# Two-layer encoder: differential and windowed attention, gMLP, FFN, gated embeddings

A Trainium2 kernel in Tile, and a series of changes to it. Each change is traced through the code, then its result is given.

The outer loop runs two layers over 1024 tokens held as eight 128-row tiles, and Python generators interleave differential attention, windowed attention, the projections and the output mixing. Most fp32 matmuls use a high and a low F32R half of each operand with three products accumulated in PSUM, and the FFN input uses seven block products per pair of 128-column blocks. SBUF tiles share slots by tag with the counts in `BUFS`, while `pick` hands out the eight PSUM banks by age and keeps held banks back. VectorE and ScalarE evacuate PSUM, GpSimd computes the powers, and the differential query and key projections, residuals and FFN activations pass through DRAM tiles. The semaphores come from tracked reads and writes, and a tile's slot is released after all its accessors.

## The inputs

The reference program's inputs, by name, type and shape:

~~~text
x: float32 [1, 1024, 1024]
p: float32 [2, 1, 1024, 256]
g_pre_mix: float32 [2, 1024]
w_in: float32 [2, 1024, 2304]
lam_q1: float32 [2, 32]
lam_k1: float32 [2, 32]
lam_q2: float32 [2, 32]
lam_k2: float32 [2, 32]
g_diff_sub: float32 [2, 64]
gmlp_ln_g: float32 [2, 256]
gmlp_ln_b: float32 [2, 256]
w_spatial: float32 [2, 4, 128, 128]
b_spatial: float32 [2, 4, 128]
swa_sinks: float32 [2, 6]
w_out: float32 [2, 1024, 1024]
g_post_mix: float32 [2, 1024]
g_pre_ffn: float32 [2, 1024]
w_ffn_in: float32 [2, 1024, 5632]
w_ffn_out: float32 [2, 2816, 1024]
g_post_ffn: float32 [2, 1024]
w_ple_up: float32 [2, 256, 1024]
w_ple_gate: float32 [2, 1024, 1024]
g_ple_gate: float32 [2, 1024]
g_ple_post: float32 [2, 1024]
~~~

## The kernel

This version passes the check below.

~~~python
import math
from contextlib import ExitStack
import numpy as np
import concourse.bass as bass
import concourse.tile as tile
from concourse import mybir
from concourse.masks import make_identity
from concourse._compat import with_exitstack
F32 = mybir.dt.float32
F32R = mybir.dt.float32r
F16 = mybir.dt.float16
BF16 = mybir.dt.bfloat16
I32 = mybir.dt.int32
AF = mybir.ActivationFunctionType
ALU = mybir.AluOpType
AX = mybir.AxisListType
P = 128
DM = 1024
S = 1024
NT = S // P
KT = DM // P
DEPTH = 2
HD = 64
DH = 6
SH = 6
GROUPS = 4
DFF = 2816
ND = DFF // P
PLE = 256
EPS = 1e-6
BIG = 1e32
HUGE = 3.0e38
C_AQ, C_AK, C_AV, C_BU, C_BV, C_CQ, C_CK, C_CV = 0, 384, 768, 1152, 1408, 1664, 2048, 2176
SLOPES = [float(np.exp2(np.float32(-8.0) * np.float32(k) / np.float32(12.0))) for k in range(1, 13)]
SWA_SLOPES, DIFF_SLOPES = SLOPES[:SH], SLOPES[SH:]
SCORE_BANKS = (0, 2)
PROJ_BANKS = (5, 6, 7)
AV_BANKS = (6, 7)
PT_BANKS = (4, 5)
FILL = "q03RrQ21"
FILL_FIRST = 5
STACK_AT = {11: (2,), 20: (3, 4, 5)}
WIDE_P = set(range(2, 28, 3)) | set(range(28, 38))
MIX_LAG = 3
GAINS_AT = 44
WO_AT = 37
BUFS = {"W": 6, "F": 2, "raw": 2, "A": 7, "P": 4, "PT": 3, "G": 2, "O": 3, "lay": 1}
@with_exitstack
def encoder_kernel(
    ctx: ExitStack,
    tc: tile.TileContext,
    x, p, g_pre_mix, w_in, lam_q1, lam_k1, lam_q2, lam_k2, g_diff_sub,
    gmlp_ln_g, gmlp_ln_b, w_spatial, b_spatial, swa_sinks, w_out, g_post_mix,
    g_pre_ffn, w_ffn_in, w_ffn_out, g_post_ffn, w_ple_up, w_ple_gate,
    g_ple_gate, g_ple_post, out,
):
    nc = tc.nc
    sb = ctx.enter_context(tc.tile_pool(name="sb", bufs=1))
    psp = ctx.enter_context(tc.tile_pool(name="ps", bufs=1, space=bass.MemoryType.PSUM))
    drp = ctx.enter_context(tc.tile_pool(name="dr", bufs=1, space=bass.MemoryType.DRAM))
    uid = [0]
    def nm(s):
        uid[0] += 1
        return f"{s}_{uid[0]}"
    def new(tag, shape, dt=F32):
        return sb.tile(shape, dt, tag=tag, name=nm(tag), bufs=BUFS[tag])
    def stat(k):
        if spos[0] + k > 256:
            spos[0] = 0
        spos[0] += k
        return stats[:, spos[0] - k : spos[0]]
    banks = psp.tile([P, 8, 512], F32, name="banks")
    stamp, held = list(range(8)), set()
    def pick(starts, width, hold):
        ok = [i for i in starts if not held & set(range(i, i + width))]
        i = min(ok, key=lambda j: max(stamp[j : j + width]))
        for j in range(i, i + width):
            stamp[j] = max(stamp) + 1
            if hold:
                held.add(j)
        return i
    def pbank2(hold=False):
        i = pick(SCORE_BANKS, 2, hold)
        return banks[:, i : i + 2]
    def pbank(among=range(4, 8), hold=False):
        i = pick(among, 1, hold)
        b = banks[:, i]
        bank_of[id(b)] = (i, b)
        return b
    bank_of = {}
    def pfree(b):
        i = bank_of[id(b)][0]
        held.discard(i)
        stamp[i] = max(stamp) + 1
    def region(dt=F32):
        return new("A", [P, 4, 1024], dt)
    def rows_regions():
        a = [region(), region()]
        def row(t):
            return a[t // 4][:, t % 4]
        row.a = a
        return row
    def x_regions():
        x = [[region(F32R) for _ in range(2)] for _ in range(2)]
        return x, lambda t: (x[t // 4][0][:, t % 4], x[t // 4][1][:, t % 4])
    stats = sb.tile([P, 256], F32, name="stats")
    spos = [0]
    ident = sb.tile([P, P], F32, name="ident")
    make_identity(nc, ident)
    neghalf = sb.tile([P, 8], F32, name="neghalf")
    nc.vector.memset(neghalf, -0.5)
    dist = sb.tile([P, 1920], F16, name="dist")
    wtab = sb.tile([P, 384], BF16, name="wtab")
    qscale = sb.tile([P, 8], F32, name="qscale")
    for j in range(3):
        for g in range(2):
            rows = slice(64 * g, 64 * g + 64)
            nc.vector.memset(qscale[rows, j : j + 1], -(32.0 ** -0.5) / DIFF_SLOPES[2 * j + g])
            nc.vector.memset(qscale[rows, 4 + j : 5 + j], -(64.0 ** -0.5) / SWA_SLOPES[j + 3 * g])
    x1_d = [[drp.tile([P, DM], F32, name=f"x1_{l}_{t}") for t in range(NT)] for l in range(DEPTH)]
    x3_d = [[drp.tile([P, DM], F32, name=f"x3_{l}_{t}") for t in range(NT)] for l in range(DEPTH - 1)]
    e_d = [[drp.tile([P, DM], F32, name=f"e_{l}_{t}") for t in range(NT)] for l in range(DEPTH)]
    f_d = [[drp.tile([P, 2, 512], F32, name=f"f_{l}_{d}") for d in range(ND)] for l in range(DEPTH)]
    pre_d = [[drp.tile([P, 2, S], F32, name=f"pre_{l}_{b}") for b in range(6)] for l in range(DEPTH)]
    def x_src(l, t):
        return x[0, t * P : (t + 1) * P, :] if l == 0 else x3_d[l - 1][t]
    def split(hi, lo, src, eng):
        nc.scalar.activation(hi, src, AF.Copy)
        eng.tensor_tensor(lo, src, hi.bitcast(F32), op=ALU.subtract)
    def pair(tag):
        if tag in "WF":
            w = new(tag, [P, 2, 1024], F32R)
            return w[:, 0], w[:, 1]
        return new(tag, [P, 1024], F32R), new(tag, [P, 1024], F32R)
    def unit(tag, pieces, eng=nc.vector, r=None, w=None):
        r = new("raw", [P, 1024]) if r is None else r
        for view, src in pieces(r):
            nc.sync.dma_start(view, src)
        w = pair(tag) if w is None else w
        split(w[0], w[1], r, eng)
        return w
    def cols_unit(tag, w, c0, eng=nc.vector):
        return unit(tag, lambda r: [(r.rearrange("p (k c) -> p k c", c=P),
                                     w[:, c0 : c0 + P].rearrange("(k p) c -> p k c", p=P))], eng)
    def rows_unit(tag, w, k, eng=nc.vector, r=None, to=None):
        return unit(tag, lambda r: [(r, w[k * P : (k + 1) * P, :])], eng, r, to)
    def rstd(ss, k, n):
        v = stat(k)
        nc.vector.tensor_scalar(v, ss, 1.0 / n, EPS, op0=ALU.mult, op1=ALU.add)
        r = stat(k)
        nc.gpsimd.tensor_tensor(r, v, neghalf[:, :k], op=ALU.pow)
        return r
    def norm(dst, src, junk, g):
        ss = stat(1)
        nc.scalar.activation(junk, src, AF.Square, accum_out=ss)
        r = rstd(ss, 1, DM)
        nc.vector.scalar_tensor_tensor(dst, src, r, g, op0=ALU.mult, op1=ALU.mult)
    def transposes(src, hf):
        pt = pbank()
        for j in range(4):
            c = (hf * 4 + j) * P
            nc.tensor.transpose(pt[:, j * P : (j + 1) * P], src[:, c : c + P], ident)
        return pt
    def to_X(src, dst):
        for hf in range(2):
            pt = transposes(src, hf)
            hi = dst[0][:, hf * 512 : (hf + 1) * 512]
            nc.scalar.activation(hi, pt, AF.Copy)
            nc.vector.tensor_tensor(dst[1][:, hf * 512 : (hf + 1) * 512], pt, hi.bitcast(F32), op=ALU.subtract)
    def gain(tag, g, l, t=None):
        t = new(tag, [P, DM]) if t is None else t
        nc.sync.dma_start(t, g[l : l + 1, :].to_broadcast([P, DM]))
        return t
    def rows_step(ps, x, units, k, halves=(0, 1)):
        for a, b in ((0, 0), (0, 1), (1, 0)):
            for hf in halves:
                nc.tensor.matmul(ps[:, hf], x[a][:, k * P : (k + 1) * P], units[k][b][:, hf * 512 : (hf + 1) * 512],
                                 start=(k == 0 and a == 0 and b == 0), stop=(k == len(units) - 1 and a == 1))
    def rows_mm(units, x):
        done = {}
        def get(t):
            if t not in done:
                done[t] = pbank2()
                for k in range(len(units)):
                    rows_step(done[t], x(t), units, k)
            return done[t]
        return get
    def cols_mm(po, w, half):
        for k in range(KT):
            for a, b in ((0, 0), (0, 1), (1, 0)):
                nc.tensor.matmul(po, w[a][:, k * P : (k + 1) * P],
                                 X[half][b][:, :, k * P : (k + 1) * P],
                                 start=(k == 0 and a == 0 and b == 0), stop=(k == KT - 1 and a == 1))
    def ple_prep(l, tags):
        pT = [pair("P") for _ in range(2)]
        for hf in range(2):
            pr = new(tags[hf], [P, 4, PLE])
            nc.sync.dma_start(pr, p[l, 0, hf * 512 : (hf + 1) * 512, :].rearrange("(t p) c -> p t c", p=P))
            for k in range(2):
                pp = pbank()
                for t in range(4):
                    nc.tensor.transpose(pp[:, t * P : (t + 1) * P], pr[:, t, k * P : (k + 1) * P], ident)
                hi = pT[k][0][:, hf * 512 : (hf + 1) * 512]
                nc.scalar.activation(hi, pp, AF.Copy)
                nc.vector.tensor_tensor(pT[k][1][:, hf * 512 : (hf + 1) * 512], pp, hi.bitcast(F32),
                                        op=ALU.subtract)
        wr = region(F32R)
        wup = [rows_unit(None, w_ple_up[l], k, r=T(6 + k) if l == 0 else None, to=(wr[:, 2 * k], wr[:, 2 * k + 1]))
               for k in range(2)]
        return wup, pT
    def ple_up(l, t, wup, pT, tag):
        ev = new(tag, [P, 2, 512])
        for hf in range(2):
            pe = pbank()
            for k in range(2):
                for a, b in ((0, 0), (0, 1), (1, 0)):
                    nc.tensor.matmul(pe, pT[k][a][:, t * P : (t + 1) * P], wup[k][b][:, hf * 512 : (hf + 1) * 512],
                                     start=(k == 0 and a == 0 and b == 0), stop=(k == 1 and a == 1))
            nc.scalar.activation(ev[:, hf], pe, AF.Copy)
        nc.sync.dma_start(e_d[l][t], ev)
    def load_wb(l, k):
        win = w_in[l]
        rows = slice(k * P, (k + 1) * P)
        return unit("W" if k < 6 else "F", lambda r: [
            (r[:, 0:384], win[rows, C_AV : C_AV + 384]),
            (r[:, 384:512], win[rows, C_CV : C_CV + 128]),
            (r[:, 512:1024], win[rows, C_BU : C_BU + 512])])
    T = rows_regions()
    X, xt = x_regions()
    up = ple_prep(0, "FF")
    gm = gain("G", g_pre_mix, 0)
    wb = []
    for t in range(NT):
        nc.sync.dma_start(T(t), x_src(0, t))
        norm(T(t), T(t), new("PT", [P, DM], BF16), gm)
        to_X(T(t), xt(t))
        ple_up(0, t, *up, "G")
        wb.append(load_wb(0, t))
    for c in range(2):
        ti = new("P", [P, 1024], I32)
        nc.gpsimd.iota(ti[:, :960], pattern=[[-1, 960]], base=896 - 960 * c, channel_multiplier=1)
        nc.scalar.activation(dist[:, 960 * c : 960 * c + 960], ti[:, :960], AF.Abs)
    tw = new("P", [P, 1024])
    nc.vector.tensor_copy(tw[:, :384], dist[:, 768:1152])
    nc.gpsimd.affine_select(out=tw[:, :384], in_=tw[:, :384], pattern=[[-1, 384]], compare_op=ALU.is_ge,
                            fill=BIG, base=256, channel_multiplier=1)
    nc.gpsimd.affine_select(out=tw[:, :384], in_=tw[:, :384], pattern=[[1, 384]], compare_op=ALU.is_ge,
                            fill=BIG, base=0, channel_multiplier=-1)
    nc.vector.tensor_copy(wtab, tw[:, :384])
    for l in range(DEPTH):
        lam_init = 0.8 - 0.6 * math.exp(-0.3 * l)
        win = w_in[l]
        lay = sb.tile([P, 288], F32, tag="lay", name=nm("lay"), bufs=BUFS["lay"])
        gsub = lay[:, 0:64]
        sinks, nsink = lay[:, 64:70], lay[:, 72:78]
        bsp = lay[:, 80:84]
        nlam = lay[:, 84:85]
        lams = lay[:, 96:224].rearrange("p (a b) -> p a b", b=32)
        nc.sync.dma_start(gsub, g_diff_sub[l : l + 1, :].to_broadcast([P, 64]))
        nc.sync.dma_start(sinks, swa_sinks[l : l + 1, :].to_broadcast([P, 6]))
        nc.sync.dma_start(bsp, b_spatial[l].rearrange("g t -> t g"))
        for i, a in enumerate((lam_q1, lam_q2, lam_k1, lam_k2)):
            nc.sync.dma_start(lams[:, i], a[l : l + 1, :].to_broadcast([P, 32]))
        nc.vector.tensor_scalar(gsub, gsub, 1.0 - lam_init, None, op0=ALU.mult)
        nc.vector.tensor_scalar(nsink, sinks, -1.0, None, op0=ALU.mult)
        lp, le = lay[:, 224:288].rearrange("p (a b) -> p a b", b=32), lay[:, 88:90]
        nc.vector.tensor_tensor(lp, lams[:, 0:2], lams[:, 2:4], op=ALU.mult)
        nc.vector.tensor_reduce(le, lp, axis=AX.X, op=ALU.add)
        nc.scalar.activation(le, le, AF.Exp)
        nc.vector.tensor_tensor(nlam, le[:, 1:2], le[:, 0:1], op=ALU.subtract)
        nc.vector.tensor_scalar(nlam, nlam, -lam_init, None, op0=ALU.add)
        mixp = new("P", [P, 1024])
        wsT, lng, lnb = mixp[:, 0:512], mixp[:, 512:768], mixp[:, 768:1024]
        wsr = new("raw", [P, 1024])
        nc.sync.dma_start(wsr[:, :512].rearrange("t (g s) -> t g s", s=P), w_spatial[l].rearrange("g t s -> t g s"))
        nc.sync.dma_start(lng, gmlp_ln_g[l : l + 1, :].to_broadcast([P, 256]))
        nc.sync.dma_start(lnb, gmlp_ln_b[l : l + 1, :].to_broadcast([P, 256]))
        pw = pbank()
        for g in range(GROUPS):
            nc.tensor.transpose(pw[:, g * P : (g + 1) * P], wsr[:, g * P : (g + 1) * P], ident)
        nc.scalar.activation(wsT, pw, AF.Copy)
        wb = wb if l == 0 else []
        while len(wb) < KT:
            wb.append(load_wb(l, len(wb)))
        bmm = rows_mm(wb, xt)
        V = region()
        def vt(t, c0, n):
            c0 += (t % 2) * 512
            return V[:, t // 2, c0 : c0 + n]
        for t in range(NT):
            ps = bmm(t)
            nc.scalar.activation(vt(t, 0, 512), ps[:, 0], AF.Copy)
            nc.scalar.activation(T(t)[:, 384:640], ps[:, 1, 0:256], AF.Copy)
            bs, mv = stat(6), stat(2)
            nc.vector.bn_stats(bs, ps[:, 1, 256:512])
            nc.vector.bn_aggr(mv, bs)
            r = rstd_var(nc, stat, neghalf, mv[:, 1:2])
            vn = T(t)[:, 640:896]
            nc.vector.tensor_scalar(vn, ps[:, 1, 256:512], mv[:, 0:1], r, op0=ALU.subtract, op1=ALU.mult)
            nc.vector.tensor_tensor(vn, vn, lng, op=ALU.mult)
            nc.vector.tensor_tensor(vn, vn, lnb, op=ALU.add)
        def proj_qk(j, qk, tag):
            w = cols_unit(tag, win, (C_AQ, C_AK)[qk] + j * P)
            for hf in range(2):
                ps = pbank(PROJ_BANKS)
                cols_mm(ps, w, hf)
                st = new("G", [P, 2, 512], F32R)
                hi, lo = st[:, 0], st[:, 1]
                if qk == 0:
                    sc = qscale[:, j : j + 1]
                    nc.scalar.activation(hi, ps, AF.Copy, scale=sc)
                    nc.vector.scalar_tensor_tensor(lo, ps, sc, hi.bitcast(F32), op0=ALU.mult, op1=ALU.subtract)
                else:
                    nc.scalar.activation(hi, ps, AF.Copy)
                    nc.vector.tensor_tensor(lo, ps, hi.bitcast(F32), op=ALU.subtract)
                nc.sync.dma_start(pre_d[l][2 * j + qk][:, :, hf * 512 : (hf + 1) * 512], st.bitcast(F32))
                yield
        def c_view(t, b):
            return T(t)[:, 640 + P * b : 768 + P * b]
        ck = []
        def proj_c(b):
            if b < 3:
                def pieces(r):
                    rv = r.rearrange("p (k c) -> p k c", c=P)
                    return [(rv[:, :, 64 * g : 64 * g + 64],
                             win[:, C_CQ + 64 * (b + 3 * g) : C_CQ + 64 * (b + 3 * g) + 64]
                             .rearrange("(k p) c -> p k c", p=P)) for g in range(2)]
                w = unit("F", pieces, nc.vector)
            else:
                w = cols_unit("F", win, C_CK)
            for hf in range(2):
                ps = pbank(PROJ_BANKS)
                cols_mm(ps, w, hf)
                if b < 3:
                    nc.scalar.activation(T.a[hf][:, :, 640 + P * b : 768 + P * b],
                                         ps.rearrange("p (t c) -> p t c", c=P),
                                         AF.Copy, scale=qscale[:, 4 + b : 5 + b])
                else:
                    if hf == 0:
                        ck.append(new("W", [P, 2, S])[:, 0])
                    nc.scalar.activation(ck[0][:, hf * 512 : (hf + 1) * 512], ps, AF.Copy)
                yield
        def swa(t, b):
            k0, k1 = max(0, t - 1), min(NT, t + 2)
            nk = k1 - k0
            off = (k0 - t + 1) * P
            n = nk * P
            nmx, ssum = stat(2), stat(2)
            pr = new("G", [P, 2, 512])
            sc2 = pbank2()
            for g in range(2):
                h = b + 3 * g
                sc = sc2[:, g]
                rows = slice(64 * g, 64 * g + 64)
                nc.tensor.matmul(sc[:, :n], c_view(t, b)[rows], ck[0][rows, k0 * P : k1 * P],
                                 start=True, stop=True)
            for g in range(2):
                h = b + 3 * g
                sc = sc2[:, g]
                pg = pr[:, g, :n]
                nc.vector.tensor_tensor_reduce(pg, sc[:, :n], wtab[:, off : off + n], SWA_SLOPES[h],
                                               nsink[:, h : h + 1], ALU.add, ALU.min, nmx[:, g : g + 1])
                nc.scalar.activation(pg, pg, AF.Exp, bias=nmx[:, g : g + 1], scale=-1.0, accum_out=ssum[:, g : g + 1])
            es = stat(2)
            nc.vector.tensor_tensor(es, nmx, sinks[:, b : b + 4 : 3], op=ALU.add)
            nc.scalar.activation(es, es, AF.Exp)
            yield
            po = pbank(AV_BANKS, hold=True)
            for g in range(2):
                pt = pbank(PT_BANKS)
                for j in range(nk):
                    nc.tensor.transpose(pt[:, j * P : (j + 1) * P], pr[:, g, j * P : (j + 1) * P], ident)
                pT_ = new("PT", [P, 512])
                nc.scalar.activation(pT_[:, :n], pt[:, :n], AF.Copy)
                for j in range(nk):
                    nc.tensor.matmul(po[64 * g : 64 * g + 64, 0:P],
                                     vt(k0 + j, 384 + 64 * g, 64), pT_[:, j * P : (j + 1) * P],
                                     start=(j == 0), stop=(j == nk - 1))
            nc.vector.tensor_tensor(ssum, ssum, es, op=ALU.add)
            rd = stat(2)
            nc.vector.reciprocal(rd, ssum)
            oT = new("O", [P, P])
            nc.scalar.activation(oT, po[:, 0:P], AF.Copy)
            pb = po[:, 256:384]
            nc.tensor.transpose(pb, oT, ident)
            nc.vector.tensor_tensor(c_view(t, b).rearrange("p (g d) -> p g d", g=2), pb.rearrange("p (g d) -> p g d", g=2),
                                    rd.unsqueeze(2).to_broadcast([P, 2, 64]), op=ALU.mult)
            pfree(po)
            yield
        late = []
        def stack(h, c):
            if h >= 4:
                if c == 0:
                    late.append(region(F32R))
                dst = late[-1][:, 2 * c : 2 * c + 2]
            else:
                dst = new("W", [P, 2, S], F32R)
            b0 = (h % 2) * 64 + c * 32
            for qk in range(2):
                base = pre_d[l][2 * (h // 2) + qk][b0 : b0 + 32]
                for i2 in range(2):
                    src = bass.AP(base.tensor, base.offset + (0 if qk == 0 else S * i2),
                                  [[S if qk == 0 else 0, 2], [2 * S, 32], [1, S]])
                    nc.sync.dma_start(dst[64 * i2 : 64 * i2 + 64, qk].bitcast(F32), src)
            return dst
        def diff(h, t, slots, i):
            nmx, s = stat(2), stat(2)
            if i not in WIDE_P:
                pr = [new("P", [P, 1024]) for _ in range(2)]
            else:
                pw = new("W", [P, 2, 1024])
                pr = [pw[:, 0], pw[:, 1]]
            for c in range(2):
                sc = pbank2()
                for hf in range(2):
                    nc.tensor.matmul(sc[:, hf], slots[c][:, 0, t * P : (t + 1) * P],
                                     slots[c][:, 1, hf * 512 : (hf + 1) * 512], start=True, stop=True)
                pc = pr[c]
                nc.vector.tensor_tensor_reduce(pc, sc.rearrange("p a b -> p (a b)"),
                                               dist[:, 896 - 128 * t : 1920 - 128 * t], DIFF_SLOPES[h], HUGE,
                                               ALU.add, ALU.min, nmx[:, c : c + 1])
                nc.scalar.activation(pc, pc, AF.Exp, bias=nmx[:, c : c + 1], scale=-1.0, accum_out=s[:, c : c + 1])
            yield
            r = stat(2)
            nc.vector.reciprocal(r, s)
            cc = stat(1)
            nc.vector.tensor_scalar(cc, r[:, 1:2], s[:, 0:1], nlam, op0=ALU.mult, op1=ALU.mult)
            if i % 2:
                nc.gpsimd.tensor_scalar(pr[1], pr[1], cc, 1.0, op0=ALU.mult, op1=ALU.mult)
                nc.gpsimd.tensor_tensor(pr[0], pr[0], pr[1], op=ALU.add)
            else:
                nc.vector.scalar_tensor_tensor(pr[0], pr[1], cc, pr[0], op0=ALU.mult, op1=ALU.add)
            po = pbank(AV_BANKS, hold=True)
            for hf in range(2):
                pt = pbank(PT_BANKS)
                for j in range(4):
                    c0 = (hf * 4 + j) * P
                    nc.tensor.transpose(pt[:, j * P : (j + 1) * P], pr[0][:, c0 : c0 + P], ident)
                pT_ = new("PT", [P, 512])
                nc.scalar.activation(pT_, pt, AF.Copy)
                for j in range(4):
                    kt = hf * 4 + j
                    col = slice(64 * (kt % 2), 64 * (kt % 2) + 64)
                    nc.tensor.matmul(po[col, 0:P], vt(kt, 64 * h, 64), pT_[:, j * P : (j + 1) * P],
                                     start=(kt < 2), stop=(kt >= NT - 2))
            oT = new("O", [P, P])
            (nc.scalar.copy if i > 40 else nc.vector.tensor_copy)(oT, po[:, 0:P])
            pb = po[:, 256:384]
            nc.tensor.transpose(pb, oT, ident)
            y = T(t)[:, 64 * h : 64 * h + 64]
            if i < 32:
                nc.scalar.activation(y, pb[:, 0:64], AF.Copy, scale=r[:, 0:1])
            else:
                nc.vector.tensor_scalar(y, pb[:, 0:64], r[:, 0:1], None, op0=ALU.mult)
            nc.vector.scalar_tensor_tensor(y, pb[:, 64:128], r[:, 0:1], y, op0=ALU.mult, op1=ALU.add)
            pfree(po)
            yield
        def diff_norm(t):
            ya = T(t)[:, 0:384].rearrange("p (h d) -> p h d", d=64)
            sq = new("PT", [P, 512])
            sv = sq[:, :384].rearrange("p (h d) -> p h d", d=64)
            nc.scalar.activation(sv, ya, AF.Square)
            ss = stat(6)
            nc.vector.tensor_reduce(ss, sv, axis=AX.X, op=ALU.add)
            r = rstd(ss, 6, 64)
            nc.vector.tensor_tensor(sv, ya, r.unsqueeze(2).to_broadcast([P, 6, 64]), op=ALU.mult)
            nc.vector.tensor_tensor(ya, sv, gsub.unsqueeze(1).to_broadcast([P, 6, 64]), op=ALU.mult)
        wo, yT = [], []
        omm = rows_mm(wo, lambda t: (yT[0][:, t % 2 * 2], yT[0][:, t % 2 * 2 + 1]))
        B = {}
        def low(out, v, hi):
            nc.vector.tensor_tensor(out, v, hi.bitcast(F32), op=ALU.subtract)
        def bview(i):
            if i not in B:
                B[i] = region(F32R).rearrange("p (a h) c -> p a (h c)", a=2)
            return [B[i][:, a].rearrange("p (k s c) -> p s k c", k=4, c=P) for a in range(2)]
        def quarter(r, h):
            return r[:, h * 512 : (h + 1) * 512].rearrange("p (k c) -> p k c", c=P)
        def operand(i, s, v):
            hi, lo = [b[:, s] for b in bview(i)]
            nc.scalar.activation(hi, v, AF.Copy)
            low(lo, v, hi)
        def quarters(r, s, h):
            return r[:, s : s + 2, h * 512 : (h + 1) * 512].rearrange("p s (k c) -> p s k c", c=P)
        def wide_operand(i, v):
            for s in (0, 2):
                hi, lo = [b[:, s : s + 2] for b in bview(i)]
                nc.scalar.activation(hi, v(s), AF.Copy)
                low(lo, v(s), hi)
        def sums(s):
            b11, b12, b22 = quarter(T(s), 0), quarter(T(s + 4), 0), quarter(T(s + 4), 1)
            nc.vector.tensor_tensor(b11, b12, b11, op=ALU.subtract)
            nc.vector.tensor_tensor(b12, b22, b12, op=ALU.subtract)
            nc.vector.tensor_tensor(b22, b22, b11, op=ALU.subtract)
        def load_wo(n):
            for _ in range(min(n, KT - len(wo))):
                k = len(wo)
                if k < 5:
                    wo.append(rows_unit("F" if k < 2 else "W", w_out[l], k, nc.gpsimd))
                else:
                    wo.append(unit("W", lambda r: [(r[64 * g : 64 * g + 64],
                                                       w_out[l, 640 + 64 * (k - 5) + 192 * g :
                                                             704 + 64 * (k - 5) + 192 * g, :]) for g in range(2)], nc.gpsimd))
        def mix_out(t):
            load_wo(KT)
            diff_norm(t)
            yield
            if t == 0:
                yT.append(region(F32R))
            to_X(T(t), (yT[0][:, t % 2 * 2], yT[0][:, t % 2 * 2 + 1]))
            yield
            xr = new("P", [P, DM])
            nc.sync.dma_start(xr, x_src(l, t))
            ps = omm(t)
            norm(T(t), ps.rearrange("p a b -> p (a b)"), T(t), gpm)
            nc.vector.tensor_tensor(T(t), T(t), xr, op=ALU.add)
            nc.sync.dma_start(x1_d[l][t], T(t))
            norm(xr, T(t), new("PT", [P, DM], BF16), gpf)
            yield
            for hf in range(2):
                pt = transposes(xr, hf)
                v = pt.rearrange("p (k c) -> p k c", c=P)
                if t < 4 and hf == 0:
                    operand(1, t, v)
                if 2 <= t < 4 and hf == 1:
                    operand(2, t, v)
                if t >= 4 and hf == 1:
                    operand(3, t - 4, v)
                nc.scalar.activation(T(t)[:, hf * 512 : (hf + 1) * 512], pt, AF.Copy)
            if t == 2:
                wide = T.a[0][:, 0:2, 512:1024].rearrange("p s (k c) -> p s k c", c=P)
                hi, lo = [b[:, 0:2] for b in bview(2)]
                nc.scalar.activation(hi, wide, AF.Copy)
                low(lo, wide, hi)
            if t >= 4:
                sums(t - 4)
            yield
        mix_step = skew(mix_out, NT, (2, 1, 0, -1))
        def chain(gens):
            for g in gens:
                yield from g
        def gmlp():
            for g in range(GROUPS):
                for hf in range(2):
                    pv = pbank()[:, 0:256].rearrange("p (t c) -> p t c", c=64)
                    nc.tensor.matmul(pv, wsT[:, g * P : (g + 1) * P], T.a[hf][:, :, 640 + 64 * g : 704 + 64 * g],
                                     start=True, stop=True)
                    ub = T.a[hf][:, :, 384 + 64 * g : 448 + 64 * g]
                    nc.vector.scalar_tensor_tensor(ub, pv, bsp[:, g : g + 1], ub, op0=ALU.add, op1=ALU.mult)
            yield
        for _ in chain((proj_qk(0, 0, "W"), proj_qk(0, 1, "W"), gmlp())):
            pass
        slots = {h: [stack(h, 0), stack(h, 1)] for h in range(2)}
        fill = chain([(proj_c(int(c)) if c in "0123" else proj_qk(1 + "qrQR".index(c) // 2, "qrQR".index(c) % 2, "F"))
                      for c in FILL])
        for _ in range(FILL_FIRST):
            next(fill)
        seq = [(h, t) for h in (0, 1, 2, 3) for t in range(NT)]
        seq += [(h, t) for t in range(NT) for h in (4, 5)]
        pend, spend = [], []
        ns, nf = 0, FILL_FIRST
        for i in range(len(seq) + 2):
            if i < len(seq):
                h, t = seq[i]
                for hh in STACK_AT.get(i, ()):
                    slots[hh] = [stack(hh, 0), stack(hh, 1)]
                if i == GAINS_AT:
                    gpm = gain("G", g_post_mix, l)
                    gpf = gain("G", g_pre_ffn, l)
                g = diff(h, t, slots[h], i)
                next(g)
                pend.append((g, h, t))
                if i >= WO_AT:
                    load_wo(1)
                while nf < min(16, FILL_FIRST + 0.558 * (i + 1)):
                    next(fill)
                    nf += 1
                while ns < min(24, 0.629 * (i - 5)):
                    sg = swa(ns % 8, [int(f) for f in FILL if f in "012"][ns // 8])
                    next(sg)
                    spend.append(sg)
                    ns += 1
            while len(spend) > (1 if ns < 24 else 0):
                next(spend.pop(0))
            while pend and (len(pend) > 1 or i >= len(seq) + (len(pend) < 2)):
                g, h, t = pend.pop(0)
                next(g)
                if h == 5 and t >= MIX_LAG:
                    next(mix_step, None)
                if i >= len(seq):
                    break
        wfi, wfo = w_ffn_in[l], w_ffn_out[l]
        early = region(F32R)
        ew = []
        for d in range(2):
            r = new("raw", [P, 1024])
            nc.sync.dma_start(r.rearrange("p (k c) -> p k c", c=P),
                              wfi[:, d * P : (d + 1) * P].rearrange("(k p) c -> p k c", p=P))
            split(early[:, 2 * d], early[:, 2 * d + 1], r, nc.vector)
            ew.append({i: [early[:, 2 * d + a, (i - 1) * 512 : i * 512] for a in range(2)] for i in (1, 2)})
        for _ in mix_step:
            pass
        def ffn_weights(d):
            R = new("F", [P, 2, 2, 512])
            for j in range(2):
                nc.sync.dma_start(R[:, j].rearrange("p h (k c) -> p (h k) c", c=P),
                                  wfi[:, j * DFF + d * P : j * DFF + (d + 1) * P].rearrange("(k p) c -> p k c", p=P))
            a11, a12, a21, a22 = R[:, 0, 0], R[:, 0, 1], R[:, 1, 0], R[:, 1, 1]
            w = ew[d] if d < 2 else {}
            if d >= 2:
                W = new("W", [P, 2, 2, 512], F32R)
                split(W[:, 0], W[:, 1], R[:, 0], nc.vector)
                w = {i: [W[:, a, i - 1] for a in range(2)] for i in (1, 2)}
            sums = [new("G", [P, 2, 512]) for _ in range(2)]
            s1, s2, s3, s4 = sums[0][:, 0], sums[0][:, 1], sums[1][:, 0], sums[1][:, 1]
            nc.vector.tensor_tensor(s1, a21, a22, op=ALU.add)
            nc.vector.tensor_tensor(s2, s1, a11, op=ALU.subtract)
            nc.vector.tensor_tensor(s4, a12, s2, op=ALU.subtract)
            nc.vector.tensor_tensor(s3, a11, a21, op=ALU.subtract)
            for v, ids in ((sums[1], (7, 3)), (sums[0], (5, 6))):
                W = new("W", [P, 2, 2, 512], F32R)
                split(W[:, 0], W[:, 1], v, nc.vector)
                w.update({i: [W[:, a, n] for a in range(2)] for n, i in enumerate(ids)})
            M = new("raw", [P, 2, 512], F32R)
            split(M[:, 0], M[:, 1], a22, nc.vector)
            w[4] = [M[:, a] for a in range(2)]
            return w
        def product(w, i):
            bank = pbank(range(8), hold=True)
            for k in range(4):
                for a, b in ((0, 0), (0, 1), (1, 0)):
                    nc.tensor.matmul(bank, w[i][a][:, k * P : (k + 1) * P], B[i][:, b, k * 512 : (k + 1) * 512],
                                     start=k == 0 and a + b == 0, stop=k == 3 and a == 1)
            return bank
        def ffn_in(d):
            w = ew[d] if d < 2 else ffn_weights(d)
            g, u = new("P", [P, 2, 512]), new("P", [P, 2, 512])
            p1 = product(w, 1)
            nc.scalar.activation(u[:, 0], p1, AF.Copy)
            pfree(p1)
            p2 = product(w, 2)
            nc.vector.tensor_tensor(g[:, 0], p2, u[:, 0], op=ALU.add)
            pfree(p2)
            nc.scalar.activation(g[:, 0], g[:, 0], AF.Silu)
            yield
            if d < 2:
                w = ffn_weights(d)
            p3 = product(w, 3)
            yield
            p5 = product(w, 5)
            yield
            p6 = product(w, 6)
            nc.vector.tensor_tensor(u[:, 0], p6, u[:, 0], op=ALU.add)
            pfree(p6)
            nc.vector.tensor_tensor(g[:, 1], p5, u[:, 0], op=ALU.add)
            nc.vector.tensor_tensor(g[:, 1], p3, g[:, 1], op=ALU.add)
            pfree(p3)
            nc.scalar.activation(g[:, 1], g[:, 1], AF.Silu)
            p7 = product(w, 7)
            nc.vector.tensor_tensor(u[:, 0], p7, u[:, 0], op=ALU.add)
            pfree(p7)
            nc.vector.tensor_tensor(u[:, 1], p5, u[:, 0], op=ALU.add)
            pfree(p5)
            nc.vector.tensor_tensor(g[:, 1], g[:, 1], u[:, 1], op=ALU.mult)
            p4 = product(w, 4)
            nc.vector.tensor_tensor(u[:, 0], u[:, 0], p4, op=ALU.subtract)
            pfree(p4)
            nc.vector.tensor_tensor(g[:, 0], g[:, 0], u[:, 0], op=ALU.mult)
            nc.sync.dma_start(f_d[l][d], g)
            yield
        gens = [ffn_in(0), ffn_in(1)]
        for g in gens:
            next(g)
        wide_operand(5, lambda s: quarters(T.a[0], s, 0))
        for g in gens:
            next(g)
        wide_operand(6, lambda s: quarters(T.a[1], s, 1))
        t4 = new("W", [P, 4, 512])
        for s in (0, 2):
            nc.vector.tensor_tensor(t4[:, s : s + 2].rearrange("p s (k c) -> p s k c", c=P), quarters(T.a[1], s, 1),
                                    quarters(T.a[0], s, 1), op=ALU.subtract)
        for g in gens:
            next(g)
        wide_operand(7, lambda s: quarters(T.a[1], s, 0))
        wide_operand(4, lambda s: quarters(t4, s, 0))
        for g in gens:
            next(g)
        for d in range(2, ND):
            for _ in ffn_in(d):
                pass
        T = rows_regions()
        for c in range(ND // 2):
            if l > 0:
                if c == 1:
                    up = ple_prep(l, "GG")
                if 2 <= c < 2 + NT:
                    ple_up(l, c - 2, *up, "G")
            ds = (2 * c, 2 * c + 1)
            fs = [unit("FW"[c % 2], lambda r: [(r, f_d[l][d].rearrange("p a c -> p (a c)"))]) for d in ds]
            ws = [rows_unit("W", wfo, d) for d in ds]
            for t in range(NT):
                for hf in range(2):
                    po = pbank(range(8))
                    for i in range(2):
                        for a, b in ((0, 0), (0, 1), (1, 0)):
                            nc.tensor.matmul(po, fs[i][a][:, t * P : (t + 1) * P], ws[i][b][:, hf * 512 : (hf + 1) * 512],
                                             start=(i == 0 and a == 0 and b == 0), stop=(i == 1 and a == 1))
                    acc = T(t)[:, hf * 512 : (hf + 1) * 512]
                    if c == 0:
                        nc.scalar.activation(acc, po, AF.Copy)
                    else:
                        nc.vector.tensor_tensor(acc, po, acc, op=ALU.add)
        X, xt = x_regions()
        gv = region()
        gpo = gain("G", g_post_ffn, l)
        gpg = gain("G", g_ple_gate, l)
        gpp = gain(None, g_ple_post, l, gv[:, 0])
        gnx = gain(None, g_pre_mix, l + 1, gv[:, 1]) if l + 1 < DEPTH else None
        wg = [rows_unit("W" if k < 6 else "F", w_ple_gate[l], k, nc.gpsimd) for k in range(KT)]
        gmm = rows_mm(wg, xt)
        def ple_tail(t):
            e, eg, y = gv[:, 1], new("G", [P, DM]), new("P", [P, DM])
            nc.sync.dma_start(e, e_d[l][t])
            nc.gpsimd.tensor_tensor(eg, e, gpp, op=ALU.mult)
            ps = pbank2()
            ss = stat(2)
            for hf in range(2):
                cols = slice(hf * 512, (hf + 1) * 512)
                for k in range(KT):
                    rows_step(ps, xt(t), wg, k, (hf,))
                sg, junk = new("PT", [P, 512]), new("PT", [P, 512])
                nc.scalar.activation(sg, ps[:, hf], AF.Sigmoid)
                nc.vector.tensor_tensor(junk, sg, e[:, cols], op=ALU.mult)
                nc.scalar.activation(junk, junk, AF.Square, accum_out=ss[:, hf : hf + 1])
                nc.vector.tensor_tensor(y[:, cols], sg, eg[:, cols], op=ALU.mult)
            sm = stat(1)
            nc.vector.tensor_tensor(sm, ss[:, 0:1], ss[:, 1:2], op=ALU.add)
            r = rstd(sm, 1, DM)
            for hf in range(2):
                cols = slice(hf * 512, (hf + 1) * 512)
                nc.vector.scalar_tensor_tensor(y[:, cols], y[:, cols], r, T(t)[:, cols], op0=ALU.mult, op1=ALU.add)
                nc.sync.dma_start(out[0, t * P : (t + 1) * P, cols], y[:, cols])
        def ple(t):
            junk = new("PT", [P, DM], BF16)
            norm(T(t), T(t), junk, gpo)
            xr = gv[:, 2]
            nc.sync.dma_start(xr, x1_d[l][t])
            nc.gpsimd.tensor_tensor(T(t), T(t), xr, op=ALU.add)
            h1 = new("P", [P, DM])
            norm(h1, T(t), h1, gpg)
            yield
            to_X(h1, xt(t))
            yield
            if l + 1 == DEPTH and t + 1 == NT:
                ple_tail(t)
                yield
                yield
            ps = gmm(t)
            sg = new("P", [P, DM])
            nc.scalar.activation(sg, ps.rearrange("p a b -> p (a b)"), AF.Sigmoid)
            er = gv[:, 3]
            nc.sync.dma_start(er, e_d[l][t])
            nc.vector.tensor_tensor(sg, sg, er, op=ALU.mult)
            norm(sg, sg, er, gpp)
            nc.vector.tensor_tensor(T(t), T(t), sg, op=ALU.add)
            if l + 1 < DEPTH:
                nc.sync.dma_start(x3_d[l][t], T(t))
                h2 = new("P", [P, DM])
                norm(h2, T(t), h2, gnx)
            else:
                nc.sync.dma_start(out[0, t * P : (t + 1) * P, :], T(t))
            yield
            if l + 1 < DEPTH:
                to_X(h2, xt(t))
            yield
        for _ in skew(ple, NT, (2, 1, 0, -1)):
            pass
def skew(fn, n, leads):
    gens = [fn(i) for i in range(n)]
    for s in range(-max(leads), n - min(leads)):
        for d in leads:
            if 0 <= s + d < n:
                next(gens[s + d])
        yield
def rstd_var(nc, stat, neghalf, var):
    v = stat(1)
    nc.vector.tensor_scalar(v, var, EPS, None, op0=ALU.add)
    r = stat(1)
    nc.gpsimd.tensor_tensor(r, v, neghalf[:, :1], op=ALU.pow)
    return r
_INS = ["x", "p", "g_pre_mix", "w_in", "lam_q1", "lam_k1", "lam_q2", "lam_k2", "g_diff_sub",
        "gmlp_ln_g", "gmlp_ln_b", "w_spatial", "b_spatial", "swa_sinks", "w_out", "g_post_mix",
        "g_pre_ffn", "w_ffn_in", "w_ffn_out", "g_post_ffn", "w_ple_up", "w_ple_gate",
        "g_ple_gate", "g_ple_post"]
_OUTS = [((1, 1024, 1024), "float32")]
def kernel(**inputs):
    import numpy as _np
    import concourse.bacc as _bacc
    import concourse.tile as _tile
    from concourse import mybir as _mybir
    from concourse.bass_utils import run_bass_kernel_spmd as _run
    nc = _bacc.Bacc("TRN2", target_bir_lowering=False, num_devices=1, dynamic_dma_scratch_size=1024)
    arrays, args = {}, []
    for name in _INS:
        a = _np.ascontiguousarray(inputs[name])
        arrays[f"in_{name}_dram"] = a
        args.append(nc.dram_tensor(f"in_{name}_dram", a.shape, _mybir.dt.from_np(a.dtype), kind="ExternalInput").ap())
    for i, (shape, dtype) in enumerate(_OUTS):
        dt = _mybir.dt.from_np(_np.dtype(dtype))
        args.append(nc.dram_tensor(f"out_{i}_dram", shape, dt, kind="ExternalOutput").ap())
    with _tile.TileContext(nc, schedule_with_timeline_sim=True) as tc:
        encoder_kernel(tc, *args)
    r = _run(nc, [arrays], core_ids=[0])
    got = tuple(r.results[0][f"out_{i}_dram"] for i in range(len(_OUTS)))
    return got[0]
~~~

## The check

Each version is built for the chip and then run in the instruction-level simulator with its race detector on. The run must end, and the outputs must be finite and agree with the reference within bounds. A version can fail by a data race (a PSUM bank conflict among them), a semaphore race, a deadlock, NaN or inf, wrong values, a read of memory that it has not written, or a refusal by the build. The simulator fills memory that was never written with NaN and refuses most reads of bytes that still belong to an earlier tile. Tile gives a tile its slot at its first write; tiles of one tag take their slots in the order in which the code first writes them, while other ready work may be reordered; a deadlock over slots is found when the kernel is built.

## Change 1, to the kernel above

~~~diff
--- before.py
+++ after.py
@@ -713,10 +713,18 @@
         X, xt = x_regions()
         gv = region()
         gpo = gain("G", g_post_ffn, l)
-        gpg = gain("G", g_ple_gate, l)
+        gcol = sb.tile([P, KT], F32, tag="gcol", name=nm("gcol"), bufs=1)
+        nc.sync.dma_start(gcol, g_ple_gate[l].rearrange("(k p) -> p k", p=P))
         gpp = gain(None, g_ple_post, l, gv[:, 0])
         gnx = gain(None, g_pre_mix, l + 1, gv[:, 1]) if l + 1 < DEPTH else None
-        wg = [rows_unit("W" if k < 6 else "F", w_ple_gate[l], k, nc.gpsimd) for k in range(KT)]
+        wg = []
+        for k in range(KT):
+            r, w = new("raw", [P, 1024]), pair("W" if k < 6 else "F")
+            nc.sync.dma_start(r, w_ple_gate[l, k * P : (k + 1) * P, :])
+            nc.scalar.activation(w[0], r, AF.Copy, scale=gcol[:, k : k + 1])
+            nc.vector.scalar_tensor_tensor(w[1], r, gcol[:, k : k + 1], w[0].bitcast(F32),
+                                           op0=ALU.mult, op1=ALU.subtract)
+            wg.append(w)
         gmm = rows_mm(wg, xt)
         def ple_tail(t):
             e, eg, y = gv[:, 1], new("G", [P, DM]), new("P", [P, DM])
@@ -745,9 +753,10 @@
             norm(T(t), T(t), junk, gpo)
             xr = gv[:, 2]
             nc.sync.dma_start(xr, x1_d[l][t])
-            nc.gpsimd.tensor_tensor(T(t), T(t), xr, op=ALU.add)
-            h1 = new("P", [P, DM])
-            norm(h1, T(t), h1, gpg)
+            nc.vector.tensor_tensor(T(t), T(t), xr, op=ALU.add)
+            h1, ss = new("P", [P, DM]), stat(1)
+            nc.scalar.activation(h1, T(t), AF.Square, accum_out=ss)
+            nc.scalar.activation(h1, T(t), AF.Copy, scale=rstd(ss, 1, DM))
             yield
             to_X(h1, xt(t))
             yield
~~~

The PLE gate's gain g_ple_gate moves out of the normalisation of h1 and into the split of the w_ple_gate rows, through a per-partition column tile gcol. Two things are to be checked: whether w[0] plus w[1] equals each weight row times the gain of that same contraction row, and whether h1, first the output of Square, holds only T(t) times rstd when to_X reads it.

The load `nc.sync.dma_start(gcol, g_ple_gate[l].rearrange("(k p) -> p k", p=P))` puts gain 128k+p on partition p of column k. `r` receives rows `k * P : (k + 1) * P`, so its partition p is row 128k+p. Both halves use `gcol[:, k : k + 1]`: ScalarE writes the scaled row rounded to F32R into `w[0]`, and VectorE writes the scaled row minus `w[0]` into `w[1]`. Their sum is the scaled row up to the rounding of a small remainder. `transposes` puts channel 128k+p on partition p of column block k, so each gain meets its own contraction row. The eight pairs fill six W and two F slots.

The Square pass writes squares into `h1` and their sum into `ss`. `rstd(ss, 1, DM)` is evaluated as an argument, so its multiply-add and power are traced before the Copy. That Copy reads `T(t)`, not `h1`, and overwrites all 1024 columns. `to_X(h1, xt(t))` follows after the `yield`, and the tracked accesses to `h1` order Square, Copy and transposes, so no square reaches X.

Verdict: it passes the check.

Result: the version passed the check.

## Change 2, to the kernel above

~~~diff
--- before.py
+++ after.py
@@ -65,7 +65,7 @@
     def new(tag, shape, dt=F32):
         return sb.tile(shape, dt, tag=tag, name=nm(tag), bufs=BUFS[tag])
     def stat(k):
-        if spos[0] + k > 256:
+        if spos[0] + k > 224:
             spos[0] = 0
         spos[0] += k
         return stats[:, spos[0] - k : spos[0]]
@@ -103,10 +103,12 @@
     def x_regions():
         x = [[region(F32R) for _ in range(2)] for _ in range(2)]
         return x, lambda t: (x[t // 4][0][:, t % 4], x[t // 4][1][:, t % 4])
-    stats = sb.tile([P, 256], F32, name="stats")
+    stats = sb.tile([P, 224], F32, name="stats")
     spos = [0]
     ident = sb.tile([P, P], F32, name="ident")
     make_identity(nc, ident)
+    fold = sb.tile([P, 64], F32, name="fold")
+    nc.vector.tensor_tensor(fold, ident[:, 0:64], ident[:, 64:128], op=ALU.add)
     neghalf = sb.tile([P, 8], F32, name="neghalf")
     nc.vector.memset(neghalf, -0.5)
     dist = sb.tile([P, 1920], F16, name="dist")
@@ -347,6 +349,7 @@
             n = nk * P
             nmx, ssum = stat(2), stat(2)
             pr = new("G", [P, 2, 512])
+            nc.gpsimd.tensor_copy(pr[:, :, n : n + 1], nsink[:, b : b + 4 : 3].unsqueeze(2))
             sc2 = pbank2()
             for g in range(2):
                 h = b + 3 * g
@@ -360,23 +363,25 @@
                 pg = pr[:, g, :n]
                 nc.vector.tensor_tensor_reduce(pg, sc[:, :n], wtab[:, off : off + n], SWA_SLOPES[h],
                                                nsink[:, h : h + 1], ALU.add, ALU.min, nmx[:, g : g + 1])
+                pg = pr[:, g, : n + 1]
                 nc.scalar.activation(pg, pg, AF.Exp, bias=nmx[:, g : g + 1], scale=-1.0, accum_out=ssum[:, g : g + 1])
-            es = stat(2)
-            nc.vector.tensor_tensor(es, nmx, sinks[:, b : b + 4 : 3], op=ALU.add)
-            nc.scalar.activation(es, es, AF.Exp)
             yield
             po = pbank(AV_BANKS, hold=True)
+            pT_ = []
             for g in range(2):
                 pt = pbank(PT_BANKS)
                 for j in range(nk):
                     nc.tensor.transpose(pt[:, j * P : (j + 1) * P], pr[:, g, j * P : (j + 1) * P], ident)
-                pT_ = new("PT", [P, 512])
-                nc.scalar.activation(pT_[:, :n], pt[:, :n], AF.Copy)
-                for j in range(nk):
+                pT_.append(new("PT", [P, 512]))
+                if g == 0:
+                    nc.scalar.activation(pT_[g][:, :n], pt[:, :n], AF.Copy)
+                else:
+                    nc.vector.tensor_copy(pT_[g][:, :n], pt[:, :n])
+            for j in range(nk):
+                for g in range(2):
                     nc.tensor.matmul(po[64 * g : 64 * g + 64, 0:P],
-                                     vt(k0 + j, 384 + 64 * g, 64), pT_[:, j * P : (j + 1) * P],
+                                     vt(k0 + j, 384 + 64 * g, 64), pT_[g][:, j * P : (j + 1) * P],
                                      start=(j == 0), stop=(j == nk - 1))
-            nc.vector.tensor_tensor(ssum, ssum, es, op=ALU.add)
             rd = stat(2)
             nc.vector.reciprocal(rd, ssum)
             oT = new("O", [P, P])
@@ -400,7 +405,7 @@
                 base = pre_d[l][2 * (h // 2) + qk][b0 : b0 + 32]
                 for i2 in range(2):
                     src = bass.AP(base.tensor, base.offset + (0 if qk == 0 else S * i2),
-                                  [[S if qk == 0 else 0, 2], [2 * S, 32], [1, S]])
+                                  [[S, 64], [1, S]] if qk == 0 else [[2 * S, 32], [0, 2], [1, S]])
                     nc.sync.dma_start(dst[64 * i2 : 64 * i2 + 64, qk].bitcast(F32), src)
             return dst
         def diff(h, t, slots, i):
@@ -445,14 +450,9 @@
                                      start=(kt < 2), stop=(kt >= NT - 2))
             oT = new("O", [P, P])
             (nc.scalar.copy if i > 40 else nc.vector.tensor_copy)(oT, po[:, 0:P])
-            pb = po[:, 256:384]
-            nc.tensor.transpose(pb, oT, ident)
-            y = T(t)[:, 64 * h : 64 * h + 64]
-            if i < 32:
-                nc.scalar.activation(y, pb[:, 0:64], AF.Copy, scale=r[:, 0:1])
-            else:
-                nc.vector.tensor_scalar(y, pb[:, 0:64], r[:, 0:1], None, op0=ALU.mult)
-            nc.vector.scalar_tensor_tensor(y, pb[:, 64:128], r[:, 0:1], y, op0=ALU.mult, op1=ALU.add)
+            pb = po[:, 256:320]
+            nc.tensor.matmul(pb, oT, fold, start=True, stop=True)
+            nc.vector.tensor_scalar(T(t)[:, 64 * h : 64 * h + 64], pb, r[:, 0:1], None, op0=ALU.mult)
             pfree(po)
             yield
         def diff_norm(t):
~~~

The sink becomes an extra column of swa's exponentials, diff merges its two output halves by a matmul with fold, stack interleaves its rows, and stats shrinks to 224 columns. Two things are to be checked: whether the interleaved accumulation groups for both g in po keep their partial sums, and whether stack's new patterns still pair each query row with its key row on one partition.

`po` is one bank. For g = 0 the matmuls write partitions 0 to 63, for g = 1 partitions 64 to 127, with `start=(j == 0)` on each group's first. The Trainium skill, "PSUM — Partial Sum Buffer", states that such a first matmul clears written bits only in the 32-partition quadrants it writes. The start for g = 1 clears quadrants 2 and 3, so the sum for g = 0 in quadrants 0 and 1 keeps its bits and j = 1 adds. The two `pT_` tiles need two of three PT slots.

A row of `pre_d` is a high part, then a low part, each S long. `[[S, 64], [1, S]]` puts part a of query row d on partition 2d+a. `[[2 * S, 32], [0, 2], [1, S]]`, offset by `S * i2`, puts part i2 of key row d there. Partition 64·i2+2d+a thus pairs row d with itself, for all four combinations.

Column n contributes exp(sink + nmx) to `ssum`; the transposes read only the first n columns. `fold` has ones at p = d and p = 64+d, so its matmul adds the halves.

Verdict: it passes the check.

Result: the version passed the check.

## Change 3, to the kernel above

~~~diff
--- before.py
+++ after.py
@@ -643,7 +643,7 @@
             pfree(p2)
             nc.scalar.activation(g[:, 0], g[:, 0], AF.Silu)
             yield
-            if d < 2:
+            if d < 3:
                 w = ffn_weights(d)
             p3 = product(w, 3)
             yield
@@ -669,7 +669,8 @@
             nc.sync.dma_start(f_d[l][d], g)
             yield
         gens = [ffn_in(0), ffn_in(1)]
-        for g in gens:
+        third = ffn_in(2)
+        for g in (*gens, third):
             next(g)
         wide_operand(5, lambda s: quarters(T.a[0], s, 0))
         for g in gens:
~~~

A third generator, ffn_in(2), is advanced through its first stage beside the first two, and ffn_weights is also called after the first yield for block 2. Two things are to be checked: whether f_d[l][2] is written from complete products when third is not resumed, and whether third's g and u can obtain P slots while the tiles of ffn_in(0) and ffn_in(1) are live.

`third` is advanced once, so it never reaches `nc.sync.dma_start(f_d[l][d], g)`. The loop `for d in range(2, ND):` creates a fresh `ffn_in(2)` that runs all its stages, with a second full weight set after its first `yield`. `f_d[l][2]` is thus written from complete products.

Tag P has four slots, and `g` and `u` of `ffn_in(0)` and `ffn_in(1)` take all four. The first write of `u` in `third`, the Copy of `p1`, needs a fifth, and its bank stays unread until then. `pick` takes the oldest free bank. Counting by age, the two generators use banks 1 to 4, and `third` puts `p1` in 5 and `p2` in 6. The `p3` products take 7 and 8, the `p5` products 1 and 2. In its last stage `ffn_in(0)` takes 3 for `p6`, 4 for `p7` and 5 for `p4`; `ffn_in(1)` then takes 6 for `p6`.

That `p4` must wait for the Copy by `third`, and that `p6` for its add, which needs the same `u`. Without them neither pair of P tiles is released, so the Copy never gets its slot. The circle is closed.

Verdict: it deadlocks.

Result: the version deadlocked.

~~~text
DeadlockException: Deadlock detected!
Tile P_475_5162 (needed by I-5175, InstActivation from kernel.py::639) is waiting for a slot of tag 'P' of pool 'sb' (bufs=4); all of that tag's slots are held by P_463_5082, P_464_5083, P_465_5111, P_466_5112.
Tile F_527_5770 (needed by I-5771, InstDMACopy from kernel.py::606) is waiting for a slot of tag 'F' of pool 'sb' (bufs=2); all of that tag's slots are held by F_509_5530, F_518_5650.
Tile raw_515_5548 (needed by I-5549, InstActivation from kernel.py::128) is waiting for a slot of tag 'raw' of pool 'sb' (bufs=2); all of that tag's slots are held by raw_482_5210, raw_508_5457.
[cut]
~~~
